# A change to a kernel

A Trainium2 kernel in Tile. Each change is traced through the code before it is run; then its result is given, and at the end why.

## The inputs

From the reference program:

~~~python
D_MODEL = 2048
BATCH = 1
SEQ = 512
DEPTH = 2
D_MIX = D_MODEL
SSD_WIDTH = D_MIX // 2
SSD_HEAD_DIM = 64
SSD_HEADS = SSD_WIDTH // SSD_HEAD_DIM
SSD_GROUPS = 2
SSD_STATE = 128
SSD_CONV = 4
SSD_CHUNK = 128
SSD_CONV_DIM = SSD_WIDTH + 2 * SSD_GROUPS * SSD_STATE
CFM_WIDTH = D_MIX // 4
CFM_KERNEL = 31
ATT_WIDTH = D_MIX // 4
ATT_HEAD_DIM = 64
ATT_V_DIM = 2 * ATT_HEAD_DIM
ATT_HEADS = ATT_WIDTH // ATT_V_DIM
Q_BLOCK = 128
ROPE_THETA = 10000.0
EPS = 1e-6
SPLIT_SIZES = (
    SSD_WIDTH,
    SSD_CONV_DIM,
    SSD_HEADS,
    CFM_WIDTH,
    CFM_WIDTH,
    CFM_WIDTH,
    ATT_HEADS * 2 * ATT_HEAD_DIM,
    ATT_HEADS * 2 * ATT_HEAD_DIM,
    ATT_HEADS * ATT_V_DIM,
    ATT_WIDTH,
)
D_IN = 6160
kernel_name = "hybrid_ssd_conformer_diffattn_parallel_heads"
_drawn_inputs = setup_inputs
def setup_inputs(seed: int = 0) -> dict:
    key = jax.random.key(seed)
    ks = jax.random.split(key, 24)
    f32 = jnp.float32
    nrm = lambda k, shape, s: jax.random.normal(k, shape, f32) * s
    u = jax.random.uniform(ks[6], (DEPTH, SSD_HEADS), f32)
    dt0 = jnp.exp(u * (math.log(0.1) - math.log(0.001)) + math.log(0.001))
    return {
        "x": nrm(ks[0], (BATCH, SEQ, D_MODEL), 1.0),
        "norm_w": 1.0 + nrm(ks[1], (DEPTH, D_MODEL), 0.02),
        "w_in": nrm(ks[2], (DEPTH, D_MODEL, D_IN), D_MODEL ** -0.5),
        "ssd_conv_w": nrm(ks[3], (DEPTH, SSD_CONV, SSD_CONV_DIM), SSD_CONV ** -0.5),
        "ssd_conv_b": nrm(ks[4], (DEPTH, SSD_CONV_DIM), 0.02),
        "ssd_dt_bias": dt0 + jnp.log(-jnp.expm1(-dt0)),
        "ssd_a_log": jnp.log(jax.random.uniform(ks[7], (DEPTH, SSD_HEADS), f32, 1.0, 16.0)),
        "ssd_d": 1.0 + nrm(ks[8], (DEPTH, SSD_HEADS), 0.1),
        "ssd_norm_w": 1.0 + nrm(ks[9], (DEPTH, SSD_WIDTH), 0.02),
        "cfm_conv_w": nrm(ks[10], (DEPTH, CFM_KERNEL, CFM_WIDTH), CFM_KERNEL ** -0.5),
        "cfm_conv_b": nrm(ks[11], (DEPTH, CFM_WIDTH), 0.02),
        "cfm_ln_w": 1.0 + nrm(ks[12], (DEPTH, CFM_WIDTH), 0.02),
        "cfm_ln_b": nrm(ks[13], (DEPTH, CFM_WIDTH), 0.02),
        "att_q_norm_w": 1.0 + nrm(ks[14], (DEPTH, ATT_HEAD_DIM), 0.02),
        "att_k_norm_w": 1.0 + nrm(ks[15], (DEPTH, ATT_HEAD_DIM), 0.02),
        "att_lambda_q1": nrm(ks[16], (DEPTH, ATT_HEAD_DIM), 0.1),
        "att_lambda_k1": nrm(ks[17], (DEPTH, ATT_HEAD_DIM), 0.1),
        "att_lambda_q2": nrm(ks[18], (DEPTH, ATT_HEAD_DIM), 0.1),
        "att_lambda_k2": nrm(ks[19], (DEPTH, ATT_HEAD_DIM), 0.1),
        "att_subln_w": 1.0 + nrm(ks[20], (DEPTH, ATT_V_DIM), 0.02),
        "w_out": nrm(ks[21], (DEPTH, D_MIX, D_MODEL), 0.5 * D_MIX ** -0.5),
    }
def setup_inputs(seed=0):
    import zlib
    import numpy as np
    out = dict(_drawn_inputs(seed))
    spreads = {}
    factors = {'norm_w': 3.501,
     'ssd_conv_b': 4.059,
     'ssd_norm_w': 5.877,
     'cfm_conv_b': 8.0,
     'cfm_ln_w': 8.0,
     'cfm_ln_b': 8.0,
     'att_q_norm_w': 8.0,
     'att_k_norm_w': 8.0,
     'att_lambda_q1': 2.979,
     'att_lambda_k1': 4.784,
     'att_lambda_q2': 6.321,
     'att_lambda_k2': 8.0,
     'att_subln_w': 8.0,
     'ssd_d': 42.695}
    for name, (base, spread) in spreads.items():
        noise = np.random.default_rng([zlib.crc32(name.encode()), seed]).standard_normal(out[name].shape)
        drawn = base * np.exp(spread * noise) if base else spread * noise
        out[name] = __import__('jax').numpy.asarray(drawn.astype(out[name].dtype))
    for name, factor in factors.items():
        out[name] = (out[name] * factor).astype(out[name].dtype)
    return out
~~~

## The kernel

This version passes the check below.

~~~python
import math
from contextlib import ExitStack, nullcontext
import concourse.bass as bass
import concourse.tile as tile
from concourse import mybir
from concourse._compat import with_exitstack
F32 = mybir.dt.float32
F32R = mybir.dt.float32r
AF = mybir.ActivationFunctionType
ALU = mybir.AluOpType
AX = mybir.AxisListType
P = 128
S = 512
D = 2048
KB = D // P
DEPTH = 2
EPS = 1e-6
NH = 16
NEG = -1e30
LEAD = 2000
PL0, PL1, CL, QL, AL0, AL1 = 1, 2, 2, 2, 3, 1
TCUT = (0, 6, 11, 16, 21, 24, 32)
CH_BC, CH_X0, CH_X1, CH_A, CH_G, CH_CZ, CH_Q, CH_K, CH_V, CH_AZ, CH_Z0, CH_Z1 = range(12)
CHUNK_COL = (2048, 1024, 1536, 2576, 3088, 3600, 4112, 4624, 5136, 5648, 0, 512)
PP_CW, PP_CB, PP_SN, PP_FW, PP_FB, PP_LW, PP_LB, PP_SL = 0, 48, 60, 68, 192, 196, 200, 204
PP_N = 205
RP_DTB, RP_AL, RP_QW, RP_KW, RP_LAM = 0, 16, 32, 96, 160
RP_N = 416
C_ID, C_TRI, C_STR, C_AM, C_ONE, C_DTS, C_ROPE = 0, 128, 256, 384, 512, 640, 656
C_N = 656 + 4 * 64
@with_exitstack
def kernel_body(
    ctx: ExitStack, tc: tile.TileContext, xT, nw, w_in, w_dt, w_out, pp, rp, dskip, consts, out
):
    nc = tc.nc
    ctx_pool = lambda name, bufs, **kw: ctx.enter_context(tc.tile_pool(name=name, bufs=bufs, **kw))
    cpool = ctx_pool("const", 1)
    big = ctx_pool("big", 1)
    wraw = ctx_pool("wraw", 2)
    wsp = ctx_pool("wsp", 4)
    work = ctx_pool("work", 4)
    small = ctx_pool("small", 3)
    lay = ctx_pool("lay", 1)
    dram = ctx_pool("dram", 1, space=bass.MemoryType.DRAM)
    ps_p = ctx_pool("ps_p", 4, space=bass.MemoryType.PSUM)
    ps_s = ctx_pool("ps_s", 4, space=bass.MemoryType.PSUM)
    V, A, G, T = nc.vector, nc.scalar, nc.gpsimd, nc.tensor
    urgent = lambda: tc.high_priority(2 * LEAD) if lead[0] else nullcontext()
    soon = lambda: tc.high_priority(LEAD)
    lead = [False]
    def rw():
        return work.tile([P, S + 4], F32, tag="rw", name="rw")[:, 0:S]
    def sa():
        return work.tile([P, S], F32, tag="sa", name="sa", bufs=3)
    def wt2():
        return work.tile([P, S], F32, tag="wT", name="wT", bufs=2)
    def psm():
        return ps_s.tile([P, S], F32, tag="ps_s", name="ps_s")
    def lt(shape, tag, dt=F32):
        return lay.tile(shape, dt, tag=tag, name=tag)
    blk = lambda n: slice(n * P, n * P + P)
    h8 = lambda ap: ap.rearrange("p (h d) -> p h d", h=8)
    v3 = lambda ap: ap.rearrange("p (a b) -> p a b", a=4)
    nwt = cpool.tile([P, DEPTH, KB], F32, name="nwt")
    cst = cpool.tile([P, C_N], F32, name="cst")
    ppt = cpool.tile([P, DEPTH, PP_N], F32, name="ppt")
    dsk = cpool.tile([P, DEPTH, 8], F32, name="dsk")
    epst = cpool.tile([P, 1], F32, name="epst")
    ident = cst[:, C_ID:C_ID + P]
    tri = cst[:, C_TRI:C_TRI + P]
    strict = cst[:, C_STR:C_STR + P]
    amask = cst[:, C_AM:C_AM + P]
    ones = cst[:, C_ONE:C_ONE + P]
    xh = [cpool.tile([P, S], F32R, name=f"xh{k}") for k in range(KB)]
    xl = [cpool.tile([P, S], F32R, name=f"xl{k}") for k in range(KB)]
    def split(hi, lo, src):
        A.copy(hi, src)
        V.tensor_tensor(lo, src, hi.bitcast(F32), ALU.subtract)
    sqx = [None]
    def put_x(k, src):
        split(xh[k], xl[k], src)
        if k == 0:
            sqx[0] = lt([P, S], "rb")
            A.activation(sqx[0], src, AF.Square)
        else:
            t = sa()
            A.activation(t, src, AF.Square)
            V.tensor_tensor(sqx[0], sqx[0], t, ALU.add)
    pace = [None]
    def weights(src, scales):
        with urgent():
            raw = wraw.tile([P, 2, S], F32, tag="wraw", name="wraw")
            nc.sync.dma_start(out=raw, in_=src)
            res = []
            for j in range(2):
                h = wsp.tile([P, S], F32R, tag="wh", name="wh")
                lo = wsp.tile([P, S], F32R, tag="wl", name="wl")
                if scales[j] is None:
                    split(h, lo, raw[:, j, :])
                else:
                    A.activation(h, raw[:, j, :], AF.Copy, scale=scales[j])
                    pace[0] = V.scalar_tensor_tensor(lo, raw[:, j, :], scales[j], h.bitcast(F32), ALU.mult,
                                                     ALU.subtract).ins
                res.append((h, lo))
        return res
    clock, queue = [0], []
    def after(n, fn):
        queue.append((clock[0] + n, fn))
    def paced(fn):
        with tc.issue_after(pace[0]):
            fn()
    def ahead(fn):
        def run():
            with soon():
                fn()
        return run
    def tick():
        clock[0] += 1
        due = [q for q in queue if q[0] <= clock[0]]
        queue[:] = [q for q in queue if q[0] > clock[0]]
        with soon():
            for _, fn in due:
                fn()
    def project(src, order, act, scales, cm, jobs=(), pre=None):
        banks = [ps_p.tile([P, S], F32, tag="ps_p", name="ps_p") for _ in range(4)]
        N = KB // 2
        for n, kk in enumerate(order):
            tick()
            if pre:
                pre(kk)
            wt = weights(src[kk], scales[2 * kk:2 * kk + 2])
            order_jb = [(j, b) for j in range(2) for b in range(4)]
            if n == N - 1:
                order_jb.sort(key=lambda jb: jb[1])
            for j, b in order_jb:
                k = 2 * kk + j
                first, last = n == 0 and j == 0, n == N - 1 and j == 1
                h, lo = wt[j]
                ah, al = act[k]
                c = blk(b)
                if cm:
                    T.matmul(banks[b], h[:, c], ah, start=first, stop=False)
                    T.matmul(banks[b], h[:, c], al, start=False, stop=False)
                    T.matmul(banks[b], lo[:, c], ah, start=False, stop=last)
                else:
                    T.matmul(banks[b], ah[:, c], h, start=first, stop=False)
                    T.matmul(banks[b], ah[:, c], lo, start=False, stop=False)
                    T.matmul(banks[b], al[:, c], h, start=False, stop=last)
            for job in jobs[len(jobs) * n // N:len(jobs) * (n + 1) // N]:
                job()
        return banks
    def rsqrt_bcast(acc, n, tag):
        ps = psm()
        T.matmul(ps, ones, acc, start=True, stop=True)
        r = lt([P, S], tag)
        A.activation(r, ps, AF.Sqrt, scale=1.0 / n, bias=epst)
        V.reciprocal(r, r)
        return r
    nc.sync.dma_start(out=nwt, in_=nw)
    V.memset(epst, EPS)
    def load_params():
        nc.sync.dma_start(out=cst, in_=consts)
        nc.sync.dma_start(out=ppt, in_=pp)
        for l in range(DEPTH):
            for half in range(2):
                nc.sync.dma_start(out=dsk[half * 64:half * 64 + 64, l, :], in_=dskip[l, half].partition_broadcast(64))
    def load_x(kk):
        if kk == 4:
            load_params()
        for k in (2 * kk, 2 * kk + 1):
            t = big.tile([P, S], F32, tag=f"xs{k}" if k < 8 else "vp"[(k - 8) // 4] + f"{k % 4}", name=f"xraw{k}")
            nc.sync.dma_start(out=t, in_=xT[k])
            put_x(k, t)
    late = []
    for l in range(DEPTH):
        lam_init = 0.8 - 0.6 * math.exp(-0.3 * l)
        col = lambda c, l=l: ppt[:, l, c:c + 1]
        rpt = lt([P, RP_N], "rpt")
        row = lambda c, n, rpt=rpt: rpt[:, c:c + n]
        xact = [(xh[k], xl[k]) for k in range(KB)]
        in_scales = [nwt[:, l, k:k + 1] for k in range(KB)]
        def in_proj(ch, cm, jobs=(), pre=None, l=l, xact=xact, in_scales=in_scales):
            return project([w_in[l, ch, kk] for kk in range(KB // 2)], range(KB // 2), xact, in_scales, cm, jobs, pre)
        psd = psm()
        wdp = []
        def dt_prep(l=l, wdp=wdp, rpt=rpt, in_scales=in_scales):
            nc.sync.dma_start(out=rpt, in_=rp[l].partition_broadcast(P))
            wd = lt([P, KB, 16], "wd")
            nc.sync.dma_start(out=wd, in_=w_dt[l])
            for q in range(4):
                t = big.tile([P, 4, P], F32R, tag=f"o{q}", name="wdp")
                V.memset(t[:, :, 32:P].bitcast(F32), 0.0)
                for j in range(4):
                    k = 4 * q + j
                    A.activation(t[:, j, 0:16], wd[:, k, :], AF.Copy, scale=in_scales[k])
                    V.scalar_tensor_tensor(t[:, j, 16:32], wd[:, k, :], in_scales[k], t[:, j, 0:16].bitcast(F32),
                                           ALU.mult, ALU.subtract)
                    wdp.append(t[:, j, :])
        def dt_mm(n, wdp=wdp, psd=psd):
            for k in (2 * n, 2 * n + 1):
                T.matmul(psd, wdp[k], xh[k], start=(k == 0), stop=False)
                T.matmul(psd, wdp[k], xl[k], start=False, stop=(k == KB - 1))
        rstd_t = lt([P, 4], "rstd_t")
        rstd = lt([P, S], "rstd")
        def x_stats(rstd=rstd, rstd_t=rstd_t):
            ps = psm()
            T.matmul(ps, ones, sqx[0], start=True, stop=True)
            A.activation(rstd, ps, AF.Sqrt, scale=1.0 / D, bias=epst)
            V.reciprocal(rstd, rstd)
            ps = psm()
            for t in range(4):
                T.matmul(ps[:, t:t + 1], sqx[0][:, blk(t)], ones[:, 0:1], start=True, stop=True)
            A.activation(rstd_t, ps[:, 0:4], AF.Sqrt, scale=1.0 / D, bias=epst)
            V.reciprocal(rstd_t, rstd_t)
        def first_pre(kk, l=l, x_stats=x_stats):
            if l == 0:
                load_x(kk)
            if kk == (7, 5)[l]:
                x_stats()
        lmul = lt([P, 2], "lmul")
        def lam_job(row=row, lam_init=lam_init):
            lm = small.tile([P, 2, 64], F32, tag="lm", name="lm", bufs=1)
            lam = row(RP_LAM, 256).rearrange("p (a b d) -> p a b d", a=2, b=2)
            V.tensor_tensor(lm, lam[:, :, 0, :], lam[:, :, 1, :], ALU.mult)
            ls = small.tile([P, 2], F32, tag="ls", name="ls", bufs=1)
            V.tensor_reduce(ls, lm, AX.X, ALU.add)
            A.activation(ls, ls, AF.Exp)
            V.memset(lmul[:, 0:1], 1.0)
            V.tensor_tensor(lmul[:, 1:2], ls[:, 1:2], ls[:, 0:1], ALU.subtract)
            V.tensor_scalar(lmul[:, 1:2], lmul[:, 1:2], lam_init, None, ALU.subtract)
        banks = in_proj(CH_BC, True, late + [dt_prep] + [lambda n=n: dt_mm(n) for n in range(8)] + [lam_job], first_pre)
        late = []
        lead[0] = True
        def evac(banks, pad=0, rstd=rstd):
            res = []
            with urgent():
                for b in banks:
                    t = work.tile([P, S + 4], F32, tag="rw", name="rw")
                    if pad:
                        V.memset(t[:, 0:pad], 0.0)
                    V.tensor_tensor(t[:, pad:pad + S], b, rstd, ALU.mult)
                    res.append(t)
            return res
        sm64 = lambda tag: lt([P, 4, 16], tag)
        dt, s1, s2, s3, a_t, acs, dec, cdec = (sm64(n) for n in ("dt", "s1", "s2", "s3", "a_t", "acs", "dec", "cdec"))
        acr = [None]
        dtr = [lt([32, S], "rc")]
        V.tensor_copy(dtr[0], psd[0:32, :])
        def dt_post(dtr=dtr, rstd_t=rstd_t, row=row, dt=dt, s1=s1, s2=s2, s3=s3, a_t=a_t):
            ps = psm()
            for t in range(4):
                T.matmul(ps[:, t * 16:t * 16 + 16], dtr[0][:, blk(t)], cst[0:32, C_DTS:C_DTS + 16], start=True, stop=True)
            V.tensor_tensor(dt, v3(ps[:, 0:64]), rstd_t.unsqueeze(2).broadcast_to([P, 4, 16]), ALU.mult)
            V.tensor_tensor(dt, dt, row(RP_DTB, 16).unsqueeze(1).broadcast_to([P, 4, 16]), ALU.add)
            V.scalar_tensor_tensor(s1, dt, -1.0, dt, ALU.mult, ALU.max)
            A.activation(s1, s1, AF.Exp, scale=-1.0)
            V.tensor_scalar(s2, s1, 2.0, None, ALU.add)
            V.reciprocal(s2, s2)
            V.tensor_tensor(s1, s1, s2, ALU.mult)
            V.tensor_tensor(s2, s1, s1, ALU.mult)
            V.tensor_scalar(s3, s2, 1.0 / 17.0, None, ALU.mult)
            for c in (15.0, 13.0, 11.0, 9.0, 7.0, 5.0, 3.0):
                V.scalar_tensor_tensor(s3, s3, 1.0 / c, s2, ALU.add, ALU.mult)
            V.tensor_scalar(s1, s1, 2.0, None, ALU.mult)
            V.scalar_tensor_tensor(s3, s3, 1.0, s1, ALU.add, ALU.mult)
            V.scalar_tensor_tensor(dt, dt, 0.0, s3, ALU.max, ALU.add)
            ea = lt([P, 16], "ea")
            A.activation(ea, row(RP_AL, 16), AF.Exp)
            V.scalar_tensor_tensor(a_t, dt, -1.0, ea.unsqueeze(1).broadcast_to([P, 4, 16]), ALU.mult, ALU.mult)
            after(3, dt_sums)
        def dt_sums(a_t=a_t, acs=acs, dec=dec, cdec=cdec, acr=acr):
            af = a_t.rearrange("p a b -> p (a b)")
            ps = psm()
            T.matmul(ps[:, 0:64], tri, af, start=True, stop=True)
            T.matmul(ps[:, 64:128], strict, af, start=True, stop=True)
            T.matmul(ps[:, 128:192], ones, af, start=True, stop=True)
            V.tensor_copy(acs, v3(ps[:, 0:64]))
            A.activation(dec, v3(ps[:, 64:128]), AF.Exp)
            A.activation(cdec, v3(ps[:, 128:192]), AF.Exp)
            ps = psm()
            for c in range(4):
                T.matmul(ps[0:16, blk(c)], a_t[:, c, :], tri, start=True, stop=True)
            r = lt([16, S], "rc")
            A.copy(r, ps[0:16, :])
            acr[0] = dram.tile([16, S], F32, name="acr")
            G.dma_start(out=acr[0], in_=r)
        def conv4(raw, ci, dst, col=col):
            w = lambda j: col(PP_CW + 4 * ci + j)
            V.tensor_scalar(dst, raw[:, 3:3 + S], w(3), None, ALU.mult)
            for j in range(3):
                V.scalar_tensor_tensor(dst, raw[:, j:j + S], w(j), dst, ALU.mult, ALU.add)
            A.activation(dst, dst, AF.Silu, bias=col(PP_CB + ci))
        raws = evac(banks, 3)
        bc = [big.tile([P, S], F32, tag=f"v{i}", name=f"bc{i}") for i in range(4)]
        bT, cT = bc[0:2], bc[2:4]
        jobs = [ahead(dt_post)] + [lambda i=i, raws=raws, bc=bc, conv4=conv4: conv4(raws[i], 8 + i, bc[i]) for i in range(4)]
        xs = [None] * 8
        st, cbm, xdt = [None] * 2, [None] * 2, [[None] * 4, [None] * 4]
        def ssd_start(g, bT=bT, cT=cT, st=st, cbm=cbm):
            st[g] = big.tile([P, 4, S], F32, tag=("kT", "qT")[g], name=f"st{g}")
            ps = psm()
            for c in range(3):
                T.transpose(ps[:, blk(c)], bT[g][:, blk(c)], ident)
            A.copy(st[g][:, 3, 0:3 * P], ps[:, 0:3 * P])
            ps = psm()
            for c in range(4):
                T.matmul(ps[:, blk(c)], bT[g][:, blk(c)], cT[g][:, blk(c)], start=True, stop=True)
            cbm[g] = lt([P, S], f"tab{g}")
            V.tensor_tensor(v3(cbm[g]), v3(ps), tri.unsqueeze(1).broadcast_to([P, 4, P]), ALU.mult)
        def ssd_chunk(g, c, xs=xs, st=st, xdt=xdt, dt=dt, dec=dec, cdec=cdec):
            bt8 = lambda t3: t3[:, c, 8 * g:8 * g + 8].unsqueeze(2).broadcast_to([P, 8, 64])
            ps = psm()
            for j in range(4):
                T.transpose(ps[:, blk(j)], xs[4 * g + j][:, blk(c)], ident)
            t = big.tile([P, S], F32, tag=f"p{c}", name=f"xdt{c}")
            V.tensor_tensor(h8(t), h8(ps), bt8(dt), ALU.mult)
            xdt[g][c] = t
            if c == 3:
                return
            dsx = sa()
            V.tensor_tensor(h8(dsx), h8(t), bt8(dec), ALU.mult)
            def state():
                ps = psm()
                T.matmul(ps, st[g][:, 3, blk(c)], dsx, start=True, stop=True)
                if c == 0:
                    A.copy(st[g][:, 0, :], ps)
                else:
                    V.tensor_tensor(h8(st[g][:, c, :]), h8(st[g][:, c - 1, :]), bt8(cdec), ALU.mult)
                    V.tensor_tensor(st[g][:, c, :], st[g][:, c, :], ps, ALU.add)
            after(CL, state)
        def ssd_pair(i, l=l, xs=xs, st=st, xdt=xdt, cbm=cbm, cT=cT, acs=acs, acr=acr):
            g, j = i // 4, i % 4
            ms = [big.tile([P, S], F32, tag=f"o{2 * (i % 2) + half}", name="m") for half in range(2)]
            e = wt2()
            for half in range(2):
                r = acr[0][2 * i + half]
                G.dma_start(out=ms[half], in_=r.partition_broadcast(P))
                G.dma_start(out=e[half * 64:half * 64 + 64, P:S], in_=r[P:S].partition_broadcast(64))
            def decays():
                for half in range(2):
                    m = ms[half]
                    for c in range(4):
                        V.tensor_scalar(m[:, blk(c)], m[:, blk(c)], acs[:, c, 2 * i + half:2 * i + half + 1], 0.0,
                                        ALU.subtract, ALU.min)
                    A.activation(m, m, AF.Exp)
                    V.tensor_tensor(m, m, cbm[g], ALU.mult)
                A.activation(e[:, P:S], e[:, P:S], AF.Exp)
            def sums():
                yd = psm()
                for half in range(2):
                    hh = (2 * i + half) % 8 * 64
                    for c in range(4):
                        T.matmul(yd[half * 64:half * 64 + 64, blk(c)], xdt[g][c][:, hh:hh + 64], ms[half][:, blk(c)],
                                 start=True, stop=True)
                V.scalar_tensor_tensor(xs[i], xs[i], dsk[:, l, i:i + 1], yd, ALU.mult, ALU.add)
                yo = psm()
                for c in range(1, 4):
                    T.matmul(yo[:, blk(c)], st[g][:, c - 1, blk(j)], cT[g][:, blk(c)], start=True, stop=True)
                V.tensor_tensor(e[:, P:S], e[:, P:S], yo[:, P:S], ALU.mult)
                V.tensor_tensor(xs[i][:, P:S], xs[i][:, P:S], e[:, P:S], ALU.add)
            after(PL0, decays)
            after(PL0 + PL1, sums)
        def conv_x(i, raws, xs=xs, conv4=conv4):
            xs[i] = big.tile([P, S], F32, tag=f"xs{i}", name=f"xs{i}")
            conv4(raws[i % 4], i, xs[i])
        def ssd_jobs(g):
            jb = [lambda: ssd_start(g)] + [lambda c=c: ssd_chunk(g, c) for c in range(4)]
            for i in range(4 * g, 4 * g + 4):
                jb += [lambda i=i: ssd_pair(i)]
            return jb
        banks = in_proj(CH_X0, True, jobs)
        raws = evac(banks, 3)
        g0 = [lambda i=i, raws=raws: conv_x(i, raws) for i in range(4)] + ssd_jobs(0)
        banks = in_proj(CH_X1, True, g0[0:8])
        raws = evac(banks, 3)
        g1 = [lambda i=i, raws=raws: conv_x(i, raws) for i in range(4, 8)] + ssd_jobs(1)
        u, ca = [], []
        banks = in_proj(CH_A, True, g0[8:] + g1[0:4])
        with urgent():
            for i in range(4):
                t = big.tile([P, 30 + S], F32, tag=f"u{i}", name=f"u{i}")
                V.memset(t[:, 0:30], 0.0)
                V.tensor_tensor(t[:, 30:30 + S], banks[i], rstd, ALU.mult)
                u.append(t)
        banks = in_proj(CH_G, True, g1[4:])
        raws = evac(banks)
        def cfm_u(raws=raws, u=u):
            for i in range(4):
                t = raws[i][:, 0:S]
                A.activation(t, t, AF.Sigmoid)
                V.tensor_tensor(u[i][:, 30:30 + S], u[i][:, 30:30 + S], t, ALU.mult)
        def cfm_taps(i, lo, hi, u=u, ca=ca, col=col):
            w = lambda j: col(PP_FW + 31 * i + j)
            if lo == 0:
                ca.append(big.tile([P, S], F32, tag=f"ca{i}", name=f"ca{i}"))
                V.tensor_scalar(ca[i], u[i][:, 30:30 + S], w(30), col(PP_FB + i), ALU.mult, ALU.add)
                lo = 1
            for j in range(lo - 1, hi - 1):
                V.scalar_tensor_tensor(ca[i], u[i][:, j:j + S], w(j), ca[i], ALU.mult, ALU.add)
        taps = [lambda i=i, lo=lo: paced(lambda: cfm_taps(i, lo, min(31, lo + 4))) for i in range(4) for lo in range(0, 31, 4)]
        def cfm_norm(ca=ca, col=col):
            mean = sa()
            V.tensor_tensor(mean, ca[0], ca[1], ALU.add)
            V.tensor_tensor(mean, mean, ca[2], ALU.add)
            V.tensor_tensor(mean, mean, ca[3], ALU.add)
            after(1, lambda: cfm_var(mean))
        def cfm_var(mean, ca=ca):
            ps = psm()
            T.matmul(ps, ones, mean, start=True, stop=True)
            mb = sa()
            A.activation(mb, ps, AF.Copy, scale=1.0 / 512)
            sqa = sa()
            for i in range(4):
                V.tensor_tensor(ca[i], ca[i], mb, ALU.subtract)
                if i == 0:
                    A.activation(sqa, ca[i], AF.Square)
                else:
                    t = sa()
                    A.activation(t, ca[i], AF.Square)
                    V.tensor_tensor(sqa, sqa, t, ALU.add)
            after(2, lambda: cfm_scale(sqa))
        def cfm_scale(sqa, ca=ca, col=col):
            rl = rsqrt_bcast(sqa, 512, "rl")
            for i in range(4):
                V.tensor_tensor(ca[i], ca[i], rl, ALU.mult)
                A.activation(ca[i], ca[i], AF.Silu, scale=col(PP_LW + i), bias=col(PP_LB + i))
        tabs = [None, None]
        def qk_tab(n, row=row, tabs=tabs):
            rpw = (RP_QW, RP_KW)[n]
            tb = lt([P, 4, 4, 32], f"tab{n}")
            rope = cst[:, C_ROPE:C_ROPE + 256].rearrange("p (t c d) -> p t c d", t=4, c=2)
            for m_, (cs, wh) in enumerate(((0, 0), (1, 1), (0, 1), (1, 0))):
                V.tensor_tensor(tb[:, :, m_, :], rope[:, :, cs, :],
                                row(rpw + 32 * wh, 32).unsqueeze(1).broadcast_to([P, 4, 32]), ALU.mult)
            tabs[n] = tb
        def evac_t(banks, rstd_t=rstd_t):
            res = []
            with urgent():
                for t in range(4):
                    x_ = rw()
                    A.activation(x_, banks[t], AF.Copy, scale=rstd_t[:, t:t + 1])
                    res.append(x_)
            return res
        qk = [None, None]
        def qk_norm(n, t, x_, tabs=tabs, qk=qk):
            if t == 0:
                qk[n] = big.tile([P, 4, S], F32, tag=("qT", "kT")[n], name=("qT", "kT")[n])
            sq = sa()
            A.activation(sq, x_, AF.Square)
            r = small.tile([P, 8], F32, tag="r8", name="r8")
            V.tensor_reduce(r, h8(sq), AX.X, ALU.add)
            A.activation(r, r, AF.Sqrt, scale=1.0 / 64, bias=epst)
            V.reciprocal(r, r)
            x3 = h8(x_)
            V.tensor_tensor(x3, x3, r.unsqueeze(2).broadcast_to([P, 8, 64]), ALU.mult)
            tab = lambda m_: tabs[n][:, t, m_:m_ + 1, :].broadcast_to([P, 8, 32])
            q_ = sa()
            q3, s3_ = h8(q_), h8(sq)
            lo_, hi_ = slice(0, 32), slice(32, 64)
            V.tensor_tensor(q3[:, :, lo_], x3[:, :, lo_], tab(0), ALU.mult)
            V.tensor_tensor(s3_[:, :, lo_], x3[:, :, hi_], tab(1), ALU.mult)
            V.tensor_tensor(q3[:, :, hi_], x3[:, :, hi_], tab(2), ALU.mult)
            V.tensor_tensor(s3_[:, :, hi_], x3[:, :, lo_], tab(3), ALU.mult)
            V.tensor_tensor(q3[:, :, lo_], q3[:, :, lo_], s3_[:, :, lo_], ALU.subtract)
            V.tensor_tensor(q3[:, :, hi_], q3[:, :, hi_], s3_[:, :, hi_], ALU.add)
            def turn():
                ps = psm()
                for h in range(4):
                    T.transpose(ps[:, blk(h)], q_[:, blk(h)], ident)
                A.copy(qk[n][:, :, blk(t)], v3(ps))
            after(QL, turn)
        tp = [taps[a:b] for a, b in zip(TCUT, TCUT[1:])]
        mix = lambda a, b: [x for n in range(max(len(a), len(b))) for x in
                            (a[len(a) * n // max(len(a), len(b)):len(a) * (n + 1) // max(len(a), len(b))]
                             + b[len(b) * n // max(len(a), len(b)):len(b) * (n + 1) // max(len(a), len(b))])]
        banks = in_proj(CH_Q, False, [cfm_u] + [lambda: qk_tab(0), lambda: qk_tab(1)] + tp[0])
        xq = evac_t(banks)
        banks = in_proj(CH_K, False, mix([ahead(lambda t=t, xq=xq: qk_norm(0, t, xq[t])) for t in range(4)], tp[1]))
        xk = evac_t(banks)
        banks = in_proj(CH_V, False, mix([ahead(lambda t=t, xk=xk: qk_norm(1, t, xk[t])) for t in range(4)], tp[2]))
        v = []
        with urgent():
            for t in range(4):
                vt = big.tile([P, S], F32, tag=f"v{t}", name=f"v{t}")
                A.activation(vt, banks[t], AF.Copy, scale=rstd_t[:, t:t + 1])
                v.append(vt)
        o = [None] * 4
        osq = lambda: big.tile([P, S], F32, tag="osq", name="osq")
        def att(qb, h, qk=qk, v=v, o=o, lmul=lmul):
            qT, kT = qk
            n, d0 = (qb + 1) * P, qb * P
            if h == 0:
                o[qb] = big.tile([P, S], F32, tag=f"o{qb}", name=f"o{qb}")
            pt = []
            sm = small.tile([P, 2], F32, tag="sm", name="sm")
            for half in range(2):
                hp = slice(half * 64, half * 64 + 64)
                ps = psm()
                T.matmul(ps[:, 0:n], qT[hp, h, d0:d0 + P], kT[hp, h, 0:n], start=True, stop=True)
                V.tensor_tensor(ps[:, d0:n], ps[:, d0:n], amask, ALU.add)
                mx = small.tile([P, 1], F32, tag="mx", name="mx")
                V.tensor_reduce(mx, ps[:, 0:n], AX.X, ALU.max)
                V.tensor_scalar(mx, mx, -0.125, None, ALU.mult)
                p_ = big.tile([P, S], F32, tag=("p0", "p2", "p4")[(4 * qb + h) % 3] if half == 0 else ("p1", "p3")[h % 2], name="p_")
                A.activation(p_[:, 0:n], ps[:, 0:n], AF.Exp, scale=0.125, bias=mx, accum_out=sm[:, half:half + 1])
                pt.append(p_)
            V.reciprocal(sm, sm)
            V.tensor_tensor(sm, sm, lmul, ALU.mult)
            V.tensor_scalar(pt[0][:, 0:n], pt[0][:, 0:n], sm[:, 0:1], None, ALU.mult)
            V.scalar_tensor_tensor(pt[0][:, 0:n], pt[1][:, 0:n], sm[:, 1:2], pt[0][:, 0:n], ALU.mult, ALU.add)
            after(AL0, lambda: att_turn(qb, h, pt[0]))
        osum = lt([P, 4, 4], "osum")
        def att_turn(qb, h, w):
            n = (qb + 1) * P
            ps = psm()
            for kb in range(qb + 1):
                T.transpose(ps[:, blk(kb)], w[:, blk(kb)], ident)
            wT = wt2()
            A.copy(wT[:, 0:n], ps[:, 0:n])
            after(AL1, lambda: att_o(qb, h, wT))
        def att_o(qb, h, wT, v=v, o=o, osum=osum):
            ps = psm()
            for kb in range(qb + 1):
                T.matmul(ps[:, 0:P], wT[:, blk(kb)], v[kb][:, blk(h)], start=(kb == 0), stop=(kb == qb))
            A.copy(o[qb][:, blk(h)], ps[:, 0:P])
            if h == 3:
                sq = osq()
                A.activation(sq, o[qb], AF.Square)
                V.tensor_reduce(osum[:, qb, :], v3(sq), AX.X, ALU.add)
                if qb == 3:
                    att_norm()
        def att_norm(osum=osum, o=o):
            A.activation(osum, osum, AF.Sqrt, scale=1.0 / P, bias=epst)
            V.reciprocal(osum, osum)
            for qb in range(4):
                V.tensor_tensor(v3(o[qb]), v3(o[qb]), osum[:, qb, :].unsqueeze(2).broadcast_to([P, 4, P]), ALU.mult)
        steps = [ahead(lambda n=n: att(n // 4, n % 4)) for n in range(16)]
        sqy = [None]
        def silus(raws):
            for t in raws:
                A.activation(t[:, 0:S], t[:, 0:S], AF.Silu)
        def gate(i, t, xs=xs, sqy=sqy):
            t = t[:, 0:S]
            V.tensor_tensor(xs[i], xs[i], t, ALU.mult)
            if i == 0:
                sqy[0] = lt([P, S], "rc")
                A.activation(sqy[0], xs[i], AF.Square)
            else:
                A.activation(t, xs[i], AF.Square)
                V.tensor_tensor(sqy[0], sqy[0], t, ALU.add)
        ry = [None]
        yact = [None] * 16
        def ssd_out(i, xs=xs, ry=ry, yact=yact):
            t = wt2()
            V.tensor_tensor(t, xs[i], ry[0], ALU.mult)
            hi = big.tile([P, S], F32R, tag=f"{'vp'[i // 4]}{i % 4}", name=f"ysh{i}")
            lo = big.tile([P, S], F32R, tag=f"xs{i}", name=f"ysl{i}")
            split(hi, lo, t)
            yact[i] = (hi, lo)
        def ssd_rms(ry=ry, sqy=sqy):
            ry[0] = rsqrt_bcast(sqy[0], 1024, "rb")
        banks = in_proj(CH_Z0, True, mix(steps[0:8], tp[3]))
        raws = evac(banks)
        banks = in_proj(CH_Z1, True, mix(steps[8:], [lambda raws=raws: silus(raws)]
                                         + [lambda i=i, raws=raws: gate(i, raws[i]) for i in range(4)] + tp[4]))
        raws = evac(banks)
        banks = in_proj(CH_AZ, False, [lambda raws=raws: silus(raws)]
                        + [lambda i=i, raws=raws: gate(4 + i, raws[i]) for i in range(4)] + tp[5] + [ssd_rms])
        yah = big.tile([P, 4, S], F32R, tag="qT", name="yah")
        yal = big.tile([P, 4, S], F32R, tag="kT", name="yal")
        zs = []
        with urgent():
            for t in range(4):
                z = rw()
                A.activation(z, banks[t], AF.Silu, scale=rstd_t[:, t:t + 1])
                zs.append(z)
        def att_out(t, zs=zs, o=o, yah=yah, yal=yal):
            V.tensor_tensor(zs[t], zs[t], o[t], ALU.mult)
            def turn():
                ps = psm()
                for h in range(4):
                    T.transpose(ps[:, blk(h)], zs[t][:, blk(h)], ident)
                split(yah[:, :, blk(t)], yal[:, :, blk(t)], v3(ps))
            after(1, turn)
        for h in range(4):
            yact[12 + h] = (yah[:, h, :], yal[:, h, :])
        banks = in_proj(CH_CZ, True, [cfm_norm] + [lambda t=t: att_out(t) for t in range(4)]
                        + [lambda i=i: ssd_out(i) for i in range(8)])
        raws = evac(banks)
        def cfm_out(i, raws=raws, ca=ca, yact=yact):
            t = raws[i][:, 0:S]
            V.tensor_tensor(t, t, ca[i], ALU.mult)
            hi = big.tile([P, S], F32R, tag=f"u{i}", name=f"ych{i}")
            lo = big.tile([P, S], F32R, tag=f"ca{i}", name=f"ycl{i}")
            split(hi, lo, t)
            yact[8 + i] = (hi, lo)
        cjobs = [lambda raws=raws: silus(raws)] + [lambda i=i: cfm_out(i) for i in range(4)]
        sls = lt([P, 1], "sls")
        V.tensor_scalar(sls, col(PP_SL), 1.0 - lam_init, None, ALU.mult)
        out_scales = [col(PP_SN + i) for i in range(8)] + [None] * 4 + [sls] * 4
        jobs = cjobs
        for dc in range(4):
            ts = []
            def res(k, ts=ts):
                t = rw()
                V.tensor_tensor(t, xh[k].bitcast(F32), xl[k].bitcast(F32), ALU.add)
                ts.append(t)
            jobs = [lambda k=4 * dc + b, res=res: res(k) for b in range(4)] + jobs if dc else jobs + [lambda k=b, res=res: res(k) for b in range(4)]
            banks = project([w_out[l, dc, kk] for kk in range(KB // 2)], (0, 1, 2, 3, 6, 7, 4, 5), yact, out_scales, True, jobs)
            jobs = []
            for b in range(4):
                k = 4 * dc + b
                with urgent():
                    V.tensor_tensor(ts[b], ts[b], banks[b], ALU.add)
                if l == DEPTH - 1:
                    nc.sync.dma_start(out=out[k], in_=ts[b])
                else:
                    jobs.append(lambda k=k, t=ts[b]: put_x(k, t))
        late = jobs
def _consts():
    import numpy as np
    i = np.arange(P)
    c = np.zeros((P, C_N), np.float32)
    c[:, C_ID:C_ID + P] = np.eye(P)
    c[:, C_TRI:C_TRI + P] = i[:, None] <= i[None, :]
    c[:, C_STR:C_STR + P] = i[:, None] > i[None, :]
    c[:, C_AM:C_AM + P] = np.where(i[None, :] <= i[:, None], 0.0, NEG)
    c[:, C_ONE:C_ONE + P] = 1.0
    h = np.arange(16)
    c[h, C_DTS + h] = 1.0
    c[h + 16, C_DTS + h] = 1.0
    inv = (1.0 / (np.float32(10000.0) ** (np.arange(0, 64, 2, dtype=np.float32) / np.float32(64)))).astype(np.float32)
    ang = (np.arange(S, dtype=np.float32)[:, None] * inv[None, :]).astype(np.float64)
    rope = np.stack([np.cos(ang), np.sin(ang)], 1).astype(np.float32)
    c[:, C_ROPE:] = rope.reshape(4, P, 64).transpose(1, 0, 2).reshape(P, 256)
    return c
def kernel(**inputs):
    import numpy as np
    import concourse.bacc as bacc
    from concourse.bass_utils import run_bass_kernel_spmd
    a = {k: np.asarray(v) for k, v in inputs.items()}
    L = DEPTH
    w_in = a["w_in"]
    cols = np.stack([w_in[:, :, c:c + S] for c in CHUNK_COL], 1)
    by_k = lambda w: np.ascontiguousarray(
        w.reshape(L, w.shape[1], KB // 2, 2, P, S).transpose(0, 1, 2, 4, 3, 5))
    blocks = lambda v: v.reshape(L, -1, P).transpose(2, 0, 1)
    taps = lambda w: w.reshape(L, w.shape[1], -1, P).transpose(3, 0, 2, 1).reshape(P, L, -1)
    pp = np.concatenate([
        taps(a["ssd_conv_w"]), blocks(a["ssd_conv_b"]), blocks(a["ssd_norm_w"]),
        taps(a["cfm_conv_w"]), blocks(a["cfm_conv_b"]), blocks(a["cfm_ln_w"]), blocks(a["cfm_ln_b"]),
        blocks(a["att_subln_w"])], axis=2)
    rp = np.concatenate([a[n] for n in (
        "ssd_dt_bias", "ssd_a_log", "att_q_norm_w", "att_k_norm_w",
        "att_lambda_q1", "att_lambda_k1", "att_lambda_q2", "att_lambda_k2")], axis=1)
    arrays = {
        "xT": np.ascontiguousarray(a["x"].reshape(S, KB, P).transpose(1, 2, 0)),
        "nw": np.ascontiguousarray(blocks(a["norm_w"])),
        "w_in": by_k(cols),
        "w_dt": np.ascontiguousarray(w_in[:, :, 2560:2576].reshape(L, KB, P, 16).transpose(0, 2, 1, 3)),
        "w_out": by_k(a["w_out"].reshape(L, D, 4, S).transpose(0, 2, 1, 3)),
        "pp": np.ascontiguousarray(pp),
        "rp": np.ascontiguousarray(rp),
        "dskip": np.ascontiguousarray(a["ssd_d"].reshape(L, 8, 2).transpose(0, 2, 1)),
        "consts": _consts(),
    }
    nc = bacc.Bacc("TRN2", target_bir_lowering=False, num_devices=1)
    args = [nc.dram_tensor(n, v.shape, mybir.dt.from_np(v.dtype), kind="ExternalInput").ap() for n, v in arrays.items()]
    out = nc.dram_tensor("out", (KB, P, S), F32, kind="ExternalOutput").ap()
    with tile.TileContext(nc) as tc, tc.manual_schedule(engines={mybir.EngineType.PE}):
        kernel_body(tc, *args, out)
    r = run_bass_kernel_spmd(nc, [arrays], core_ids=[0])
    got = r.results[0]["out"]
    return np.ascontiguousarray(np.asarray(got).reshape(D, S).T).reshape(1, S, D)
~~~

## The check

Each version is built for the chip and then run in the instruction-level simulator with its race detector on. The run must end, and the outputs must be finite and agree with the reference within bounds. A version can fail by a data race, a semaphore race, a deadlock, NaN or inf, wrong values, a read of memory that it has not written, or a refusal by the build. The simulator fills memory that was never written with NaN and refuses most reads of bytes that still belong to an earlier tile. Tile gives a tile its slot at its first write; tiles of one tag take their slots in the order in which the code first writes them, while other ready work may be reordered; a deadlock over slots is found when the kernel is built.

## Change 1, to the kernel above

~~~diff
--- before.py
+++ after.py
@@ -485,23 +485,37 @@
                 A.activation(vt, banks[t], AF.Copy, scale=rstd_t[:, t:t + 1])
                 v.append(vt)
         o = [None] * 4
-        osq = lambda: big.tile([P, S], F32, tag="osq", name="osq")
-        def att(qb, h, qk=qk, v=v, o=o, lmul=lmul):
-            qT, kT = qk
+        parts = [None] * 4
+        def head(h, qk=qk, parts=parts):
+            for half in range(2):
+                own, other = slice(half * 64, half * 64 + 64), slice(64 - half * 64, 128 - half * 64)
+                q_, k_ = qk[0][own, h, :], qk[1][own, h, :]
+                qs = lt([P, S], ("rb", "rl")[half], F32R)
+                kh = lt([P, S], f"kh{half}", F32R)
+                kl = lt([P, S], f"tab{half}", F32R)
+                A.copy(kh[own, :], k_)
+                A.copy(qs[own, :], q_)
+                A.copy(kh[other, :], k_)
+                V.tensor_tensor(qs[other, :], q_, qs[own, :].bitcast(F32), ALU.subtract)
+                V.tensor_tensor(kl[own, :], k_, kh[own, :].bitcast(F32), ALU.subtract)
+                V.tensor_tensor(kl[other, :], k_, kh[own, :].bitcast(F32), ALU.subtract)
+                parts[half] = (qs, kh, kl)
+        def att(qb, h, o=o, lmul=lmul, parts=parts):
             n, d0 = (qb + 1) * P, qb * P
             if h == 0:
                 o[qb] = big.tile([P, S], F32, tag=f"o{qb}", name=f"o{qb}")
             pt = []
             sm = small.tile([P, 2], F32, tag="sm", name="sm")
             for half in range(2):
-                hp = slice(half * 64, half * 64 + 64)
+                qs, kh, kl = parts[half]
                 ps = psm()
-                T.matmul(ps[:, 0:n], qT[hp, h, d0:d0 + P], kT[hp, h, 0:n], start=True, stop=True)
+                T.matmul(ps[:, 0:n], qs[:, d0:d0 + P], kh[:, 0:n], start=True, stop=False)
+                T.matmul(ps[:, 0:n], qs[:, d0:d0 + P], kl[:, 0:n], start=False, stop=True)
                 V.tensor_tensor(ps[:, d0:n], ps[:, d0:n], amask, ALU.add)
                 mx = small.tile([P, 1], F32, tag="mx", name="mx")
                 V.tensor_reduce(mx, ps[:, 0:n], AX.X, ALU.max)
                 V.tensor_scalar(mx, mx, -0.125, None, ALU.mult)
-                p_ = big.tile([P, S], F32, tag=("p0", "p2", "p4")[(4 * qb + h) % 3] if half == 0 else ("p1", "p3")[h % 2], name="p_")
+                p_ = big.tile([P, S], F32, tag=("p0", "p2", "p4")[(4 * h + qb) % 3] if half == 0 else ("p1", "p3")[qb % 2], name="p_")
                 A.activation(p_[:, 0:n], ps[:, 0:n], AF.Exp, scale=0.125, bias=mx, accum_out=sm[:, half:half + 1])
                 pt.append(p_)
             V.reciprocal(sm, sm)
@@ -524,7 +538,7 @@
                 T.matmul(ps[:, 0:P], wT[:, blk(kb)], v[kb][:, blk(h)], start=(kb == 0), stop=(kb == qb))
             A.copy(o[qb][:, blk(h)], ps[:, 0:P])
             if h == 3:
-                sq = osq()
+                sq = sa()
                 A.activation(sq, o[qb], AF.Square)
                 V.tensor_reduce(osum[:, qb, :], v3(sq), AX.X, ALU.add)
                 if qb == 3:
@@ -534,7 +548,11 @@
             V.reciprocal(osum, osum)
             for qb in range(4):
                 V.tensor_tensor(v3(o[qb]), v3(o[qb]), osum[:, qb, :].unsqueeze(2).broadcast_to([P, 4, P]), ALU.mult)
-        steps = [ahead(lambda n=n: att(n // 4, n % 4)) for n in range(16)]
+        def att_step(n):
+            if n % 4 == 0:
+                after(1, lambda: head(n // 4))
+            after(2, lambda: att(n % 4, n // 4))
+        steps = [ahead(lambda n=n: att_step(n)) for n in range(16)]
         sqy = [None]
         def silus(raws):
             for t in raws:
~~~

### Trace

1. Hunks in order.
 - (a) `osq` goes, and with it the `big` tag "osq".
 - (b) `parts` and `head(h)` come in. They use `lay` tags rb, rl, tab0, tab1 (already present) and kh0, kh1 (new), all F32R [128,512].
 - (c) `att` reads `parts` and does two F32R matmuls of K=128 into one `psm` bank, in place of one F32 matmul of K=64.
 - (d) The `p_` tag indices become `(4*h+qb)%3` and `qb%2`.
 - (e) `sq = sa()` in `att_o`.
 - (f) `att_step` delays `head` by 1 tick and `att` by 2, with h as the outer index.

2. Does SBUF still fit? Growth is 4096 for kh0/kh1 less 2048 for osq. Bytes per partition, small tiles padded to 32:
 - const: 128+3648+1664+64+32+65536 = 71072.
 - wraw 8192, wsp 16384.
 - work: rw 4·2080=8320, sa 6144, wT 4096.
 - small: 512+32+9·32 = 832.
 - lay: rb 2048, rpt 1664, wd 1024, rstd_t 32, rstd 2048, lmul 32, eight sm64 2048, rc 2048, ea 64, tab0/1 4096, rl 2048, osum 64, sls 32, kh 4096 = 21344.
 - big: xs 16384, v and p0–p3 16384, p4 2048, o 8192, qT/kT 16384, u 4·2176=8704, ca 8192 = 76288.
 
 The total is 212672. The Trainium skill's SBUF page gives 224−16 = 208 KiB = 212992. It fits with at most 320 bytes over. Any further hidden reservation is not in the printed lines.

3. Are the operands of `head` legal? For half=0, own=0:64 and other=64:128; for half=1, own=64:128 and other=0:64. `A.copy(kh[other,:], k_)` reads 64 partitions from one base and writes 64 at the other; both bases are quadrant starts. `V.tensor_tensor(qs[other, :], q_, qs[own, :]...)` has both SBUF inputs starting on own. The VectorE page's hang and its build refusal concern inputs in different quadrants, and here they are the same; only the output moves. Every tile fed to the F32R matmul is written with F32R outputs, both operands are F32R, and the output is F32 PSUM. Closed.

4. Is the algebra right? The rows of qs are q_hi on own and q_lo on other. kh holds k_hi on both halves. kl holds k−k_hi on both, since `kl[other]` also subtracts `kh[own]`. The first matmul gives q_hi·k_hi+q_lo·k_hi; the second gives q_hi·k_lo+q_lo·k_lo. That is all four products, one more than `project` keeps. All 128 rows of each tile are written before the matmuls read it. The norm weights are about 8, so raw scores run to hundreds; an error left by splitting both operands stays small after ·0.125. The group is `start=True` then `start=False` in a private bank over the same columns 0:n, so the second adds. No fault.

5. Does `head(0)` see finished qk? Let T be the clock at Z0 n=0. In CH_V the list is b,a0,b,a1,b,a2,b,a3,b (9 jobs), and n=7 takes indices 7 and 8, so `qk_norm(1,3)` runs at T−1. Its `after(QL, turn)` falls due at T+1. Step 0 runs at T, so `head(0)` is also due at T+1. The queue keeps append order: turn was appended at T−1, head at T. Turn therefore writes `qk[1][:, :, blk(3)]` first in code, and Tile tracks the read after it. One tick less would have broken this; as written it holds.

6. Does `parts` change under a pending `att`? Z0 has 13 jobs (8 steps, 5 taps): slots s0 | s1,b | s2 | s3,b | s4,b | s5 | s6,b | s7,b, one step per tick. Z1 has 16 jobs, two per tick, one step each. So step n runs at T+n and its att at T+n+2. att(3,0) is step 3, due T+5, appended at T+3. `head(1)` is due T+5, appended at T+4. att goes first, then head replaces `parts`, then att(0,1) at T+6. Likewise head(2) at T+9 follows att(3,1), and head(3) at T+13 follows att(3,2). The `n` in the nested lambdas is `att_step`'s own parameter.

7. Could the single-slot tags deadlock? PE order is fixed as written. head(1)'s writes to rb, rl, kh and tab wait for att(3,0)'s matmuls, which stand earlier on PE, and those take their operands only from head(0). There is no cycle. Other users:
 - rb: `sqx` is read in CH_BC; `ry` is written by `ssd_rms`, last of 14 AZ jobs, at T+23, after att(3,3) at T+17.
 - rl: `cfm_scale` runs in CZ, later.
 - tab0/tab1: the qk tables are last read by `qk_norm` in CH_K and at T−1, both before T+1.

8. p tags: att n at T+n+2 appends its turn for T+n+5. att n+3 uses the same half-0 tag, is due T+n+5 and is appended at T+n+3. The turn was appended at T+n+2, so the transposes reading `pt[0]` stand before the new write and its PE work. The half-1 tile is read inside the same att, so alternation suffices. `4*h+qb` equals n, so the period stays 3 across heads.

9. wT has two slots. At T+n+6, turn(n+1) comes before att_o(n), giving two live; turn(n+2) comes at T+n+7, after att_o(n). That holds. psm has four banks; each tile's readers wait on nothing later on PE.

10. Does reordering by head break `o` or `osum`? `o[qb]` is made at h==0, T+2..T+5. Its tags last held `m` tiles of pairs used through CH_G, long done. At h==3 all four column blocks of `o[qb]` are written. `att_norm` fires on (qb 3, h 3), the last step: turn T+20, att_o T+21, inside AZ (T+16..T+23). `att_out`, which reads `o`, starts in CZ. The v reads end at T+21 and `ssd_out` retakes v and p tags in CZ. `yah`/`yal` take qT/kT after head(3) at T+13.

11. `sq = sa()`: three slots, the earlier `q_` tiles are released by turns up to T+1, and the next users (`cfm_norm`) come in CZ. sq dies at its reduce. No hold.

12. Weighing: no ordering, slot, legality or value fault was found. The riskiest new access is head(0)'s read of the last key block, closed by queue append order in `after`. The remaining risk is the narrow space margin, then F32R rounding. The forecast is that the version passes.

Verdict before the run: it passes the check (chance of passing: 87 in 100).

### Result

The version passed the check.

## Why change 1 passed

A near version read memory that it had not written, or went out of bounds:

~~~text
RuntimeError: Attempt to read data for sbuf tensor kT_3094 (id: 486) accessed memory that's potentially conflicting with
  - st0_1192 (line 300, id: 218)
~~~

From that version to this one:

~~~diff
--- before.py
+++ after.py
@@ -551,6 +551,6 @@
         def att_step(n):
             if n % 4 == 0:
-                head(n // 4)
-            after(1, lambda: att(n % 4, n // 4))
+                after(1, lambda: head(n // 4))
+            after(2, lambda: att(n % 4, n // 4))
         steps = [ahead(lambda n=n: att_step(n)) for n in range(16)]
         sqy = [None]
~~~

The version holds because `head` reads all 512 columns of `qk[1]` only after the last `turn` has filled block 3. `qk_norm(1, 3)` runs in the last CH_V block, at T−1 if CH_Z0 begins at T, and its `after(QL, turn)` with QL = 2 falls due at T+1. `att_step(0)` runs at T, and `after(1, lambda: head(n // 4))` also falls due at T+1. `tick` filters `queue` in append order, so `turn` is issued first.

The near version called `head(n // 4)` directly at T, a tick before that `turn`. Its `A.copy(kh[own, :], k_)` and the other reads of `k_` covered block 3 before the code had written it. Those bytes still belonged to `st0`, which has the same tag, "kT". The message names exactly `kT_3094` and `st0_1192`.

The deciding rule comes from the check and the message: the simulator refuses most reads of bytes still held by an earlier tile, and the read of `kT` here was refused. Tile tracks only writes that stand earlier in code, so its semaphores cannot repair a read issued before its producer. The attention call also moved from `after(1, ...)` to `after(2, ...)`, which keeps it one tick behind `head`; at an equal tick, append order alone would also have put it after `head`.

On a chip. No chip run of this version is shown, and a pass in the simulator leaves that open.

The trace in hindsight. The forecast was right, and step 5 decided it: it found `turn` and `head(0)` both due at T+1, with `turn` appended first, and said "One tick less would have broken this", which the near run shows. Step 10 is false in "used through CH_G": the last pair starts in CH_G's eighth block and its `sums` comes PL0+PL1 = 3 ticks later, in CH_Q's third block. That is still before T+2, so the conclusion stands. The space total recounts to 212672, leaving at most 320 bytes, and the build settles that it fits. The pass also settles, for the simulator, the operand forms and the precision of the split scores. Step 4 judged the size of the score error without computing it; the other steps rest on counts or on the printed code.

To carry over. When a job that reads a whole tile moves in a tick-delayed queue, compute the due tick of the last job that writes any block of that tile, and where the ticks are equal compare the append order.
